# A change to a kernel

A Trainium2 kernel in raw Bass. Each change is traced through the code before it is run; then its result is given, and at the end why.

## The inputs

From the reference program:

~~~python
D_MODEL = 1024
BATCH = 1
SEQ = 512
DEPTH = 1
HEAD_DIM = 64
NSA_HEADS = 8
NSA_KV_HEADS = 2
NSA_REP = NSA_HEADS // NSA_KV_HEADS
CMP_LEN = 32
CMP_STRIDE = 16
CMP_HID = 256
SEL_LEN = 64
SEL_TOPN = 16
WINDOW = 512
SEL_FORCE = 1e4
MLA_HEADS = 8
Q_LORA = 256
KV_LORA = 128
QK_NOPE = 64
QK_ROPE = 32
V_DIM = 64
ROPE_THETA = 10000.0
N_BUCKETS = 32
MAX_DISTANCE = 2048
PEER_HEADS = 8
PEER_NKEYS = 128
PEER_EXPERTS = PEER_NKEYS * PEER_NKEYS
PEER_QDIM = 256
PEER_TOPK = 16
PEER_CHUNK = 128
Q_BLOCK = 128
EPS = 1e-6
NEG = -1e30
NSA_WIDTH = NSA_HEADS * HEAD_DIM
MLA_WIDTH = MLA_HEADS * V_DIM
KV_WIDTH = NSA_KV_HEADS * HEAD_DIM
IN_SIZES = (NSA_WIDTH,) + (KV_WIDTH,) * 6 + (3 * NSA_HEADS, Q_LORA, KV_LORA, QK_ROPE)
IN_TOTAL = NSA_WIDTH + 6 * KV_WIDTH + 3 * NSA_HEADS + Q_LORA + KV_LORA + QK_ROPE
kernel_name = "hymba_nsa_mla_peer_block"
_drawn_inputs = setup_inputs
def setup_inputs(seed: int = 0) -> dict:
    key = jax.random.key(seed)
    k = jax.random.split(key, 26)
    L = DEPTH
    def nrm(kk, shape, scale):
        return jax.random.normal(kk, shape, jnp.float32) * scale
    def gain(kk, shape):
        return 1.0 + 0.05 * jax.random.normal(kk, shape, jnp.float32)
    positions = (jnp.arange(SEQ, dtype=jnp.int32)[None, :]
                 + jax.random.randint(k[1], (BATCH, 1), 0, 4096, dtype=jnp.int32))
    return {
        "x": nrm(k[0], (BATCH, SEQ, D_MODEL), 1.0),
        "positions": positions,
        "norm1_g": gain(k[2], (L, D_MODEL)),
        "w_in": nrm(k[3], (L, D_MODEL, IN_TOTAL), D_MODEL ** -0.5),
        "cmp_pos": nrm(k[4], (L, CMP_LEN, HEAD_DIM), 0.1),
        "cmp_k_w1": nrm(k[5], (L, CMP_LEN * HEAD_DIM, CMP_HID), (CMP_LEN * HEAD_DIM) ** -0.5),
        "cmp_k_w2": nrm(k[6], (L, CMP_HID, HEAD_DIM), CMP_HID ** -0.5),
        "cmp_v_w1": nrm(k[7], (L, CMP_LEN * HEAD_DIM, CMP_HID), (CMP_LEN * HEAD_DIM) ** -0.5),
        "cmp_v_w2": nrm(k[8], (L, CMP_HID, HEAD_DIM), CMP_HID ** -0.5),
        "t5_bias": nrm(k[9], (N_BUCKETS, NSA_HEADS), 0.5),
        "q_norm_g": gain(k[10], (L, Q_LORA)),
        "w_q_up": nrm(k[11], (L, Q_LORA, MLA_HEADS * (QK_NOPE + QK_ROPE)), Q_LORA ** -0.5),
        "kv_norm_g": gain(k[12], (L, KV_LORA)),
        "w_kv_up": nrm(k[13], (L, KV_LORA, MLA_HEADS * (QK_NOPE + V_DIM)), KV_LORA ** -0.5),
        "grp_norm_nsa": gain(k[14], (L, NSA_WIDTH)),
        "grp_norm_mla": gain(k[15], (L, MLA_WIDTH)),
        "w_out": nrm(k[16], (L, NSA_WIDTH + MLA_WIDTH, D_MODEL), (NSA_WIDTH + MLA_WIDTH) ** -0.5),
        "norm2_g": gain(k[17], (L, D_MODEL)),
        "peer_wq": nrm(k[18], (L, D_MODEL, PEER_HEADS * PEER_QDIM), D_MODEL ** -0.5),
        "peer_keys1": nrm(k[19], (L, PEER_NKEYS, PEER_QDIM // 2), (PEER_QDIM // 2) ** -0.5),
        "peer_keys2": nrm(k[20], (L, PEER_NKEYS, PEER_QDIM // 2), (PEER_QDIM // 2) ** -0.5),
        "peer_u": nrm(k[21], (L, PEER_EXPERTS, D_MODEL), D_MODEL ** -0.5),
        "peer_v": nrm(k[22], (L, PEER_EXPERTS, D_MODEL), PEER_HEADS ** -0.5),
        "final_g": gain(k[23], (D_MODEL,)),
    }
def setup_inputs(seed=0):
    import zlib
    import numpy as np
    out = dict(_drawn_inputs(seed))
    spreads = {}
    factors = {}
    for name, (base, spread) in spreads.items():
        noise = np.random.default_rng([zlib.crc32(name.encode()), seed]).standard_normal(out[name].shape)
        drawn = base * np.exp(spread * noise) if base else spread * noise
        out[name] = jnp.asarray(drawn.astype(out[name].dtype))
    for name, factor in factors.items():
        out[name] = (out[name] * factor).astype(out[name].dtype)
    return out
~~~

## The kernel

This version passes the check below. Parts that the changes do not touch are left out, as marked.

~~~python
from contextlib import ExitStack
import numpy as np
import concourse.bass as bass
from concourse import mybir
F32 = mybir.dt.float32
F32R = mybir.dt.float32r
BF16 = mybir.dt.bfloat16
I32 = mybir.dt.int32
U32 = mybir.dt.uint32
ALU = mybir.AluOpType
ACT = mybir.ActivationFunctionType
X = mybir.AxisListType.X
P = 128
D = 1024
S = 512
# ... lines 16 to 18 left out
HEADS = 8
GROUPS = 2
NSA_W = HEADS * DH
CMP_LEN, CMP_STRIDE, CMP_HID = 32, 16, 256
# ... lines 23 to 26 left out
HALF = ROPE // 2
# ... lines 28 to 39 left out
NKEYS = 128
TOPK = 16
PH = 8
GT = QT - 1
DT = GT * P
SLOTS = PH * TOPK
# ... lines 46 to 52 left out
class Region:
    def __init__(self, nc, start, end):
        self.nc, self.at, self.end = nc, start, end
    def take(self, name, shape, dt=F32):
        size = int(np.prod(shape[1:])) * (2 if dt == BF16 else 4)
        tensor = self.nc.alloc_sbuf_tensor_at(name, shape, dt, offset=self.at)
        self.at += (size + 31) // 32 * 32
        assert self.at <= self.end, (name, self.at, self.end)
        return tensor
# ... lines 62 to 69 left out
def project(nc, io, m, psum):
    with ExitStack() as ctx:
        sb = m.scratch().take
        m.spent = []
        def sem(name):
            m.spent.append(ctx.enter_context(nc.semaphore(name)))
            return m.spent[-1]
        early = m.early()
        h_hi = early.take("hn_hi", [P, KD, S], F32R)
        h_lo = early.take("hn_lo", [P, KD, S], F32R)
        early = m.early()
        part = early.take("part", [P, 4, QT, HEADS, HALF])
# ... lines 82 to 129 left out
        step, red_ok, trig_ok, gate_e = sem("rope_step"), sem("red_ok"), sem("trig_ok"), sem("gate_e")
# ... lines 131 to 159 left out
        def _(pool):
# ... lines 161 to 167 left out
            pool.affine_select(out=m.mask[:, S - P:S], in_=m.mask[:, S - P:S], compare_op=ALU.is_ge, fill=NEG,
                               base=0, pattern=[[-1, P]], channel_multiplier=1)
            pool.affine_select(out=m.seen[:, :], in_=m.seen[:, :], compare_op=ALU.is_ge, fill=0.0,
                               base=-(CMP_LEN - 1), pattern=[[0, 1]], channel_multiplier=1).then_inc(ones_ok, 1)
# ... lines 172 to 277 left out
        def _(dve):
            chain = [0]
            def link(ins):
                chain[0] += 1
                ins.then_inc(step, 1)
                dve.wait_ge(step, chain[0])
# ... lines 284 to 362 left out
            def blocks():
                dve.wait_ge(pair_ok, 128)
                for c in range(2):
                    for g in range(GROUPS):
                        raw = pairs[:, c, g, :]
                        raw = bass.AP(tensor=raw.tensor, offset=raw.offset,
# ... lines 369 to 537 left out
def attend(nc, io, m, psum):
# ... lines 539 to 547 left out
    with ExitStack() as ctx:
        sb = m.scratch().take
        def sem(name):
            return ctx.enter_context(nc.semaphore(name))
# ... lines 552 to 555 left out
        top = sb("top", [P, n_units, 4])
# ... lines 557 to 706 left out
        def _(dve):
            chain = [0]
            def link(ins):
                chain[0] += 1
                ins.then_inc(c_step, 1)
                dve.wait_ge(c_step, chain[0])
            def factor(u):
                i, b, h = units[u]
                dve.wait_ge(e_ok, u + 1)
                gate = m.gate[:, i, :].rearrange("p (h b) -> p b h", b=3)
# ... lines 717 to 772 left out
def output(nc, io, m, psum):
    with ExitStack() as ctx:
        sb = m.scratch().take
        def sem(name):
            return ctx.enter_context(nc.semaphore(name))
# ... lines 778 to 871 left out
        def _(pe):
# ... lines 873 to 900 left out
            for t in range(QT):
                pe.wait_ge(y_dg, t + 1)
                for k in range(KD):
                    mm = pe.matmul(psum[:, k, t * P:(t + 1) * P], m.x[:, t, k * P:(k + 1) * P], scale[:, t, :],
                                   start=True, stop=True)
                    if t == QT - 1:
# ... lines 907 to 912 stand in the diff
class Chain:
    def __init__(self, dve, step, pause):
        self.dve, self.step, self.pause, self.n = dve, step, pause, 0
    def link(self, ins, before_max=False):
        self.n += 1
        ins.then_inc(self.step, 1)
# ... lines 919 to 950 stand in the diff
            return ctx.enter_context(nc.semaphore(name))
        raw, keys = m.wq_raw, m.keys
# ... lines 953 to 962 left out
        def _(pool):
            pool.tensor_tensor(m.h_raw[:, :, :], m.h_hi[:, :, 0:DT].bitcast(F32), m.h_lo[:, :, 0:DT].bitcast(F32),
                               ALU.add).then_inc(m.hraw_ok, 1)
# ... lines 966 to 992 left out
        def _(dve):
            def split(h, c):
                dve.wait_ge(hi_ok, 2 * h + 1 + c)
                dve.tensor_tensor(lo[:, c].rearrange("p k n -> p (k n)"), raw[:, c].rearrange("p k n -> p (k n)"),
                                  hi[:, c].rearrange("p k n -> p (k n)").bitcast(F32), ALU.subtract).then_inc(lo_ok, 1)
            def scores(h, c):
                dve.wait_ge(s_mm, 2 * h + 1 + c)
                for t in range(QT):
                    ins = dve.tensor_copy(peer_score(m, t, h, c), psum[:, 2 + c, t * P:(t + 1) * P])
                ins.then_inc(s_ok, 1)
            chain = Chain(dve, r_step, m.pause)
            split(0, 0)
            split(0, 1)
            for h in range(rounds):
                if h + 1 < rounds:
                    for c in range(2):
                        split(h + 1, c)
# ... lines 1010 to 1017 stand in the diff
                for c in range(2):
                    pe.wait_ge(lo_ok, 2 * h + 1 + c)
                    if not first:
# ... lines 1021 to 1034 left out
N_TILES = NKEYS
ROUNDS = N_TILES // 2
QUAD = 4
CHUNK = P
CHUNKS = DT // CHUNK
QUADS = CHUNK // QUAD
U_BUFS = 4
# ... lines 1042 to 1068 stand in the diff
    for (a, x), (b, y) in zip(points, points[1:]):
# ... lines 1070 to 1075 stand in the diff
    return sum(u_buf(j) == u_buf(i) for j in range(i + 1))
def u_before(i):
    return max((j for j in range(i) if u_buf(j) == u_buf(i)), default=None)
def experts(nc, io, m, psum):
    with ExitStack() as ctx:
        sb = m.scratch().take
        def sem(name):
            return ctx.enter_context(nc.semaphore(name))
# ... lines 1084 to 1088 left out
        lo_ok = sem("ulo_ok")
        a_out, w_out = m.a_out, m.w_out
        r_step, routed_ok, g_exp, g_norm, slot_mm, slots_ok = (
            sem("r_step"), sem("routed_ok"), sem("g_exp"), sem("g_norm"), sem("slot_mm"), sem("slots_ok"))
        hot_ok, is1_ok, w_mm, w_ok = sem("hot_ok"), sem("is1_ok"), sem("w_mm"), sem("w_ok")
        iota_ok = sem("iota_ok")
        eid_ok, dot_ok, sact_ok, coef_ok = sem("eid_ok"), sem("dot_ok"), sem("sact_ok"), sem("coef_ok")
        ug_in = [sem(f"ug_in{k}") for k in range(U_RING)]
        block = ctx.enter_context(nc.Block())
        own = slice(SLOTS, 2 * SLOTS)
        def raw(i):
# ... lines 1100 to 1102 left out
        def _(sp):
            def load(i):
                j = u_before(i)
                if j is not None and j < WHOLE:
                    sp.wait_ge(a_mm, j + 1)
                elif j is not None:
                    sp.wait_ge(lo_ok, j - WHOLE + 1)
                sp.dma_start(raw(i), io.uT[i]).then_inc(raw_in[u_buf(i)], 16)
            def store(i):
                sp.wait_ge(a_ok, i + 1)
                sp.dma_start(io.acts[i], act_out[:, i % 2, :]).then_inc(a_out[i % 2], 16)
            load(2)
            for i in range(N_TILES):
                if i + 3 < N_TILES:
                    load(i + 3)
                if i == N_TILES - 2:
                    for c in range(2):
                        sp.wait_ge(lo_ok, N_TILES - 6 + c - WHOLE + 1)
                        sp.dma_start(m.v_first[:, c, :, DT:S],
                                     io.v[c * P:(c + 1) * P, :].rearrange("p (k n) -> p k n", k=KD)
# ... lines 1123 to 1135 stand in the diff
            pool.wait_ge(eid_ok, 1)
            for s in range(SLOTS):
                k = s % U_RING
                if s >= U_RING:
                    pool.wait_ge(dot_ok, s - U_RING + 1)
# ... lines 1141 to 1144 left out
        def _(act):
            def split(i):
                act.wait_ge(raw_in[u_buf(i)], 16 * u_loads(i))
                act.activation(hi[:, i % 2], raw(i), ACT.Copy).then_inc(hi_ok, 1)
            def gelu(i):
# ... lines 1150 to 1152 left out
                act.activation(act_out[:, c, :], psum[:, c, 0:DT], ACT.Gelu).then_inc(a_ok, 1)
            def soften(n, first, count):
                act.wait_ge(routed_ok, n)
                cols = slice(first * SLOTS, (first + count) * SLOTS)
                act.activation(m.routed[:, 2, cols], m.routed[:, 2, cols], ACT.Exp).then_inc(g_exp, 1)
# ... lines 1158 to 1166 stand in the diff
                    split(i + 1)
# ... lines 1168 to 1190 stand in the diff
            link = chain.link
# ... lines 1192 to 1208 stand in the diff
                g3 = m.routed[:, 2, part * SLOTS:(part + 1) * SLOTS].rearrange("p (u k) -> p u k", k=TOPK)
                link(dve.tensor_reduce(m.gsum[:, 0, :], g3, X, ALU.add))
# ... lines 1211 to 1221 stand in the diff
                def twice(x):
                    return x.unsqueeze(2).to_broadcast([P, CHUNK, 2])
                for c in range(2):
                    dve.tensor_copy(m.slot_key[:, c], twice(psum[:, 4, c * P:(c + 1) * P]))
                src = psum[:, 4, 2 * P:3 * P]
                link(dve.tensor_copy(m.slot_gate[:, 0], twice(src)))
                for n in range(1, 3):
                    link(dve.tensor_tensor(m.slot_rest[:, :], src, m.slot_gate[:, n - 1, :, 0], ALU.subtract))
                    ins = dve.tensor_copy(m.slot_gate[:, n], twice(m.slot_rest[:, :]))
                    if n == 1:
                        link(ins)
                    src = m.slot_rest[:, :]
                ins.then_inc(slots_ok, 1)
                dve.wait_ge(slots_ok, ch + 1)
            def dot(s):
                k = s % U_RING
                dve.wait_ge(ug_in[k], 16 * (s // U_RING) + 16)
                dve.tensor_tensor_reduce(m.u_rows[:, k, :], m.u_rows[:, k, :], m.h_tok[:, :], 1.0, 0.0,
                                         ALU.mult, ALU.add, m.sdot[:, s:s + 1]).then_inc(dot_ok, 1)
            def rest(i):
                dve.wait_ge(hi_ok, i - WHOLE + 1)
                dve.tensor_tensor(lo[:, i % 2], raw(i), hi[:, i % 2].bitcast(F32), ALU.subtract).then_inc(lo_ok, 1)
            def hots(q):
                cols = slice(q % QUADS * QUAD, (q % QUADS + 1) * QUAD)
                if q >= 2:
                    dve.wait_ge(w_mm, q - 1)
                def each(x):
                    return x[:, cols, :].unsqueeze(2).to_broadcast([P, QUAD, NKEYS // 2, 2])
                def pairs(x):
                    return x.rearrange("p t (a b) -> p t a b", b=2)
                iota = m.iota_pairs[:, :, :].unsqueeze(1).to_broadcast([P, QUAD, NKEYS // 2, 2])
                dve.tensor_tensor(pairs(m.is1[:, q % 2]), iota, each(m.slot_key[:, 0]), ALU.is_equal
                                  ).then_inc(is1_ok, 1)
                dve.tensor_tensor(pairs(m.hot2[:, q % 2]), iota, each(m.slot_key[:, 1]), ALU.is_equal)
                dve.wait_ge(is1_ok, q + 1)
                for g in range(3):
                    ins = dve.tensor_tensor(pairs(m.hot1[:, q % 2, g]), pairs(m.is1[:, q % 2]), each(m.slot_gate[:, g]),
# ... lines 1259 to 1299 stand in the diff
        @block.tensor
        def _(pe):
            def tile(i):
                c = i % 2
                if i < WHOLE:
                    pe.wait_ge(raw_in[u_buf(i)], 16 * u_loads(i))
                else:
                    pe.wait_ge(lo_ok, i - WHOLE + 1)
                if i >= 2:
                    pe.wait_ge(a_ok, i - 1)
                if i < WHOLE:
                    for k in range(KD):
                        mm = pe.matmul(psum[:, c, 0:DT], raw(i)[:, k, :], m.h_raw[:, k, :], start=(k == 0), stop=(k == KD - 1))
                else:
                    mm = product3(pe, psum[:, c, 0:DT], hi[:, c], lo[:, c], m.h_hi[:, :, 0:DT], m.h_lo[:, :, 0:DT])
                mm.then_inc(a_mm, 1)
            def turn(ch):
                pe.wait_ge(g_norm, ch + 1)
                if ch:
                    pe.wait_ge(slots_ok, ch)
# ... lines 1320 to 1322 left out
            def gates(q):
                if q >= 2:
                    pe.wait_ge(w_ok, q - 1)
# ... lines 1326 to 1328 left out
                        mm = pe.matmul(psum[:, 2 + q % 2, j * P:(j + 1) * P], m.hot2[:, q % 2, j, :],
                                       m.hot1[:, q % 2, g, j, :], start=(g == 0), stop=(g == 2))
# ... lines 1331 to 1341 stand in the diff
        def sem(name):
# ... lines 1343 to 1349 stand in the diff
        stat = sb("fstat", [P, 4, QT])
# ... lines 1351 to 1362 stand in the diff
        vg_in = [sem(f"vg_in{k}") for k in range(V_RING)]
# ... lines 1364 to 1395 stand in the diff
            sp.wait_ge(f_out, 16 * QT)
        @block.gpsimd
        def _(pool):
# ... lines 1399 to 1405 left out
            for c in range(2):
                pool.wait_ge(vlo_ok[c], 1)
                pool.wait_ge(m.a_out[c], 16 * ROUNDS)
# ... lines 1409 to 1411 left out
        def _(act):
            def split(r, c, first=False):
# ... lines 1414 to 1417 left out
                else:
                    act.wait_ge(o_mm, 2 * r - 1 + c)
                    act.activation(hi[:, c, :], raw[:, c, :], ACT.Copy).then_inc(vhi_ok, 1)
                act.wait_ge(wa_ok, 2 * r + 1 + c)
                act.activation(wa_hi[:, c, :], wa[:, c, :], ACT.Copy).then_inc(wahi_ok, 1)
# ... lines 1423 to 1427 left out
            for i, t in enumerate(order):
# ... lines 1429 to 1431 left out
                else:
                    act.wait_ge(vlo_ok[0], ROUNDS)
                act.activation(junk, x2[:, t, :], ACT.Square, accum_out=stat[:, 0, t:t + 1]).then_inc(f_sq, 1)
                act.wait_ge(f_var, i + 1)
                act.activation(stat[:, 2, t:t + 1], stat[:, 1, t:t + 1], ACT.Sqrt).then_inc(f_std, 1)
        @block.vector
# ... lines 1438 to 1451 stand in the diff
                                  hi[:, c, :].bitcast(F32).rearrange("p (k n) -> p k n", k=KD), ALU.subtract
                                  ).then_inc(vlo_ok[c], 1)
# ... lines 1454 to 1456 left out
            def accumulate(s):
# ... lines 1458 to 1463 left out
                return dve.scalar_tensor_tensor(out=x2[:, GT, :], in0=v_rows[k][:, :], scalar=m.coef[:, s:s + 1],
                                                in1=x2[:, GT, :], op0=ALU.mult, op1=ALU.add)
            for j in range(N_TILES):
                weigh(j)
# ... lines 1468 to 1474 stand in the diff
                dve.tensor_tensor(xt, psum[:, 2 * t:2 * t + 2, :], xt, ALU.add).then_inc(f_add, 1)
            for i, t in enumerate(order):
# ... lines 1477 to 1484 left out
                dve.scalar_tensor_tensor(out=x2[:, t, :], in0=x2[:, t, :], scalar=stat[:, 3, t:t + 1], in1=fg[:, :],
                                         op0=ALU.mult, op1=ALU.mult).then_inc(f_ok, 1)
        @block.tensor
        def _(pe):
            def tile(r, c, first=False, last=False):
                pe.wait_ge(vlo_ok[c], r + 1)
                pe.wait_ge(walo_ok, 2 * r + 1 + c)
                for t in range(GT):
                    ts = slice(t * P, (t + 1) * P)
                    for b in range(2):
                        bs = slice(b * S, (b + 1) * S)
                        for n, (w, v) in enumerate(((wa_hi, hi), (wa_hi, lo), (wa_lo, hi))):
                            mm = pe.matmul(psum[:, 2 * t + b, :], w[:, c, ts], v[:, c, bs],
                                           start=(first and n == 0), stop=(last and n == 2), skip_group_check=True)
                    if last:
                        mm.then_inc(t_mm, 1)
                if not last:
                    mm.then_inc(o_mm, 1)
# ... lines 1503 to 1509 left out
def hymba_peer_layer(nc, io):
    KB = 1024
    m = Memory()
    base = (nc.sbuf_base + 63) // 64 * 64
    end = nc.sbuf_usable_end
    shared = base + 1 * KB + 64
    late = shared + 32 * KB
    rows = late + 16 * KB
# ... lines 1518 to 1524 stand in the diff
    m.x = Region(nc, rows, rest).take("x_rows", [P, QT, D])
    kept = Region(nc, rest, end)
# ... lines 1527 to 1534 left out
    m.gate = kept.take("gate", [P, QT, 3 * HEADS])
# ... lines 1536 to 1552 left out
    with ExitStack() as own:
# ... lines 1554 to 1561 left out
        m.scratch = lambda: Region(nc, kept.at, end)
        early = m.early()
# ... lines 1564 to 1566 left out
        m.scratch = lambda: Region(nc, attend_free, tail)
# ... lines 1568 to 1573 left out
        dense_at = late
        after = late + 2 * NKEYS * CHUNK * 4
        first = Region(nc, after, tail)
        m.h_tok = first.take("h_tok", [P, D])
        work = first.at
        m.wq_raw = first.take("wq_raw", [P, 2, KD, P])
        m.keys = first.take("keysT", [P, 2, NKEYS])
# ... lines 1581 to 1607 stand in the diff
        u_at = end // 32 * 32 - 8 * KB
        act_bytes, h_bytes = 2 * DT * 4, KD * DT * 4
        m.u_raw = Region(nc, u_at, end).take("u_raw", [P, 2, KD, P])
        m.hraw_ok = own.enter_context(nc.semaphore("hraw_ok"))
# ... lines 1612 to 1614 left out
        slots = Region(nc, work, u_at)
        m.eid = slots.take("eid", [P, SLOTS], U32)
        m.sdot = slots.take("sdot", [P, SLOTS])
        m.sact = m.sdot
# ... lines 1619 to 1622 left out
        m.iota_pairs = slots.take("iota_pairs", [P, NKEYS // 2, 2], BF16)
        m.is1 = slots.take("is1", [P, 2, QUAD, NKEYS], BF16)
        m.hot2 = slots.take("hot2", [P, 2, QUAD, NKEYS], BF16)
# ... lines 1626 to 1635 stand in the diff
        experts(nc, io, m, psum)
        m.scratch = lambda: Region(nc, kept_to, end)
# ... lines 1638 to 1646 left out
def layout(inputs):
# ... lines 1648 to 1658 left out
    q, kc, vc, ks, vs, kw, vw, gates, cq, ckv, kr = cuts
# ... lines 1660 to 1678 left out
        "w_out": tiles(a["w_out"][0]),
# ... lines 1680 to 1688 left out
class Dram:
    def __init__(self, nc, arrays):
# ... lines 1691 to 1693 left out
        def scratch(name, shape):
            return nc.dram_tensor(name, shape, F32, kind="Internal").ap()
# ... lines 1696 to 1710 left out
        self.w_out = given("w_out")
# ... lines 1712 to 1718 left out
        self.final_g = given("final_g")
        self.bias_rows = scratch("bias_rows", (HEADS, BIAS_L))
# ... lines 1721 to 1727 stand in the diff
    from concourse.bass_utils import run_bass_kernel_spmd
    arrays = layout(inputs)
# ... lines 1730 to 1733 left out
~~~

## The check

Each version is built for the chip and then run in the instruction-level simulator with its race detector on. The run must end, and the outputs must be finite and agree with the reference within bounds. A version can fail by a data race, a semaphore race, a deadlock, NaN or inf, wrong values, a read of memory that it has not written, or a refusal by the build. The simulator fills memory that was never written with NaN and refuses most reads of bytes that still belong to an earlier tile.

## Change 1, to the kernel above

~~~diff
--- before.py
+++ after.py
@@ -907,6 +907,10 @@
                         mm.then_inc(yT_mm, 1)
 LOW = -3.0e38
 ROUTE_STEPS = 4
+PAIRS = PH // 2
+LATE_PAIRS = 1
+WIDE_TO = TOPK + 7 * 8
+CANDS = WIDE_TO + 8
 def peer_score(m, t, h, c):
     part, at = {GT: (m.ps_early, 0), 0: (m.ps_early, 1), 1: (m.ps_late, 0), 2: (m.ps_late, 1)}[t]
     return part[:, (at * PH + h) * 2 + c, :]
@@ -919,32 +923,47 @@
         self.dve.wait_ge(self.step, self.n)
         if before_max:
             self.dve.memset(self.pause[:, :], 0.0)
-def route(dve, chain, m, t, h, step):
+def route(dve, chain, m, t, pair, step):
     link = chain.link
-    sides = (peer_score(m, t, h, 0), peer_score(m, t, h, 1))
+    heads = (2 * pair, 2 * pair + 1)
+    sides = [(n, h, c, 2 * n + c, peer_score(m, t, h, c)) for n, h in enumerate(heads) for c in range(2)]
     if step == 0:
-        dve.max(m.best[:, 0, 0:8], sides[0])
-        link(dve.max(m.best[:, 1, 0:8], sides[1]), True)
-        for c, x in enumerate(sides):
-            dve.max_index(m.where[:, c, h, 0:8], m.best[:, c, 0:8], x)
-            ins = dve.match_replace(m.cur2[:, c, :], m.best[:, c, 0:8], x, LOW)
+        for n, h, c, k, x in sides:
+            ins = dve.max(m.best[:, c, n, 0:8], x)
+        link(ins, True)
+        for n, h, c, k, x in sides:
+            dve.max_index(m.where[:, c, h, 0:8], m.best[:, c, n, 0:8], x)
+            ins = dve.match_replace(m.cur2[:, k, :], m.best[:, c, n, 0:8], x, LOW)
         link(ins, True)
     elif step == 1:
-        dve.max(m.best[:, 0, 8:16], m.cur2[:, 0, :])
-        link(dve.max(m.best[:, 1, 8:16], m.cur2[:, 1, :]), True)
-        for c in range(2):
-            ins = dve.max_index(m.where[:, c, h, 8:16], m.best[:, c, 8:16], m.cur2[:, c, :])
+        for n, h, c, k, x in sides:
+            ins = dve.max(m.best[:, c, n, 8:16], m.cur2[:, k, :])
+        link(ins, True)
+        for n, h, c, k, x in sides:
+            ins = dve.max_index(m.where[:, c, h, 8:16], m.best[:, c, n, 8:16], m.cur2[:, k, :])
         link(ins)
     elif step == 2:
-        link(dve.tensor_tensor(m.cand[:, :].rearrange("p (a b) -> p a b", a=TOPK),
-                               m.best[:, 0, :].unsqueeze(2).to_broadcast([P, TOPK, TOPK]),
-                               m.best[:, 1, :].unsqueeze(1).to_broadcast([P, TOPK, TOPK]), ALU.add), True)
-        link(dve.max(m.ctop[:, h, 0:8], m.cand[:, :]), True)
-        dve.max_index(m.cpos[:, h, 0:8], m.ctop[:, h, 0:8], m.cand[:, :])
-        link(dve.match_replace(m.cand2[:, :], m.ctop[:, h, 0:8], m.cand[:, :], LOW), True)
+        one, two = m.best[:, 0], m.best[:, 1]
+        dve.tensor_tensor(m.cand[:, :, 0:TOPK], one[:, :, 0:1].to_broadcast([P, 2, TOPK]), two, ALU.add)
+        dve.tensor_tensor(m.cand[:, :, TOPK:WIDE_TO].rearrange("p n (a b) -> p n a b", b=8),
+                          one[:, :, 1:8].unsqueeze(3).to_broadcast([P, 2, 7, 8]),
+                          two[:, :, 0:8].unsqueeze(2).to_broadcast([P, 2, 7, 8]), ALU.add)
+        link(dve.tensor_tensor(m.cand[:, :, WIDE_TO:CANDS], one[:, :, 8:TOPK],
+                               two[:, :, 0:1].to_broadcast([P, 2, 8]), ALU.add), True)
+        for n, h in enumerate(heads):
+            ins = dve.max(m.ctop[:, h, 0:8], m.cand[:, n, :])
+        link(ins, True)
+        for n, h in enumerate(heads):
+            dve.max_index(m.cpos[:, h, 0:8], m.ctop[:, h, 0:8], m.cand[:, n, :])
+            ins = dve.match_replace(m.cand2[:, n, :], m.ctop[:, h, 0:8], m.cand[:, n, :], LOW)
+        link(ins, True)
     else:
-        link(dve.max(m.ctop[:, h, 8:16], m.cand2[:, :]), True)
-        link(dve.max_index(m.cpos[:, h, 8:16], m.ctop[:, h, 8:16], m.cand2[:, :]), True)
+        for n, h in enumerate(heads):
+            ins = dve.max(m.ctop[:, h, 8:16], m.cand2[:, n, :])
+        link(ins, True)
+        for n, h in enumerate(heads):
+            ins = dve.max_index(m.cpos[:, h, 8:16], m.ctop[:, h, 8:16], m.cand2[:, n, :])
+        link(ins, True)
 def peer_scores(nc, io, m, psum):
     with ExitStack() as ctx:
         def sem(name):
@@ -1010,8 +1029,9 @@
                 for c in range(2):
                     scores(h, c)
                 dve.wait_ge(s_ok, 2 * h + 2)
-                for step in range(ROUTE_STEPS):
-                    route(dve, chain, m, GT, h, step)
+                if h % 2 and h // 2 < PAIRS - LATE_PAIRS:
+                    for step in range(ROUTE_STEPS):
+                        route(dve, chain, m, GT, h // 2, step)
         @block.tensor
         def _(pe):
             def turn(h, first):
@@ -1042,27 +1062,27 @@
 U_RING = 7
 V_RING = 5
 ORDER = (0, 2, 1)
-WHOLE = 64
-TURN_AT = (18, 68, 111)
-STRETCH = 40
-RESTS = (5, 10)
-TAIL_QUADS = 2
+WHOLE = 60
+PART = 32
+PARTS = CHUNK // PART
+PART_QUADS = PART // QUAD
+FIRST_QUAD = 17
+DENSER = 108
+SPARSER = 56
 EARLY_DOTS = 6
-DOTS_AT = ((TURN_AT[0], EARLY_DOTS), (TURN_AT[0] + STRETCH, 78), (TURN_AT[1], 80), (TURN_AT[1] + STRETCH - 2, SLOTS))
-STEPS_AT = (((TURN_AT[0], 0), (TURN_AT[0] + STRETCH - 4, PH * 4)),
-            ((TURN_AT[0] + STRETCH, 0), (TURN_AT[1] + 6, PH * 4)))
+DOTS_BY = 76
+def quad_tile(q):
+    if q < SPARSER:
+        return FIRST_QUAD + q * (DENSER - FIRST_QUAD) // SPARSER
+    return DENSER + (q - SPARSER) // 2
+TURN_AT = tuple(quad_tile(ch * QUADS) - 1 for ch in range(CHUNKS))
+DOTS_AT = ((TURN_AT[0], EARLY_DOTS), (WHOLE, DOTS_BY), (DENSER, SLOTS))
+STEPS_AT = (((TURN_AT[0], 0), (TURN_AT[1] - 4, PAIRS * ROUTE_STEPS)),
+            ((TURN_AT[1], 0), (TURN_AT[2] - 4, PAIRS * ROUTE_STEPS)))
 def chunk_at(ch):
     return (1, 0, 1)[ch]
 def quads_of(i):
-    for ch in range(2):
-        k = i - TURN_AT[ch]
-        if 1 <= k <= STRETCH:
-            g, k = divmod(k - 1, 10)
-            if k + 1 in RESTS:
-                return []
-            return [ch * QUADS + g * 8 + [j for j in range(10) if j + 1 not in RESTS].index(k)]
-    k = i - TURN_AT[2] - 1
-    return [2 * QUADS + k * TAIL_QUADS + b for b in range(TAIL_QUADS)] if k >= 0 else []
+    return [q for q in range(CHUNKS * QUADS) if quad_tile(q) == i]
 def due(points, i):
     if i <= points[0][0]:
         return points[0][1]
@@ -1070,6 +1090,8 @@
         if i <= b:
             return x + -(-(y - x) * (i - a) // (b - a))
     return points[-1][1]
+def gates_of(io, first, count):
+    return io.gates.rearrange("q b a t -> b q a t")[:, :, first:first + count, :]
 def u_buf(i):
     return i % U_BUFS if i < N_TILES - 4 else i % 2
 def u_loads(i):
@@ -1123,13 +1145,14 @@
                                      ).then_inc(m.v_in[c], 16)
                         sp.wait_ge(a_out[c], 16)
                         sp.wait_ge(dot_ok, SLOTS)
-                        sp.dma_start(m.acts_in[:, c, :], io.acts[c]).then_inc(m.ag_in[c], 16)
-                        sp.wait_ge(w_out, 32)
-                        sp.dma_start(m.gates_in[:, c, :], io.gates[c]).then_inc(m.ag_in[c], 16)
+                        sp.dma_start(m.acts_in[:, c, :], io.acts[c]).then_inc(m.a_in[c], 16)
+                    for part in range(PARTS):
+                        sp.wait_ge(w_out[part], 16)
+                    sp.dma_start(m.gates_in[:, :, :, :], gates_of(io, 0, 2)).then_inc(m.g_in[0], 16)
                 store(i)
         @block.gpsimd
         def _(pool):
-            pool.iota(m.iota[:, :], pattern=[[1, TOPK]], base=0, channel_multiplier=0,
+            pool.iota(m.iota[:, :, :], pattern=[[1, TOPK], [0, TOPK]], base=0, channel_multiplier=0,
                       allow_small_or_imprecise_dtypes=True).then_inc(iota_ok, 1)
             pool.iota(m.iota_pairs[:, :, :], pattern=[[2, NKEYS // 2], [1, 2]], base=0, channel_multiplier=0,
                       allow_small_or_imprecise_dtypes=True).then_inc(iota_ok, 1)
@@ -1158,9 +1181,13 @@
             def evict(q):
                 ch, n = divmod(q, QUADS)
                 act.wait_ge(w_mm, q + 1)
-                act.activation(m.dense[:, chunk_at(ORDER[ch]), :, n * QUAD:(n + 1) * QUAD].rearrange("p a t -> p t a"),
+                part, j = divmod(n, PART_QUADS)
+                if ch == 1 and j == 0:
+                    act.wait_ge(w_out[part], 16)
+                if ch == 2 and n == 2 * PART_QUADS:
+                    act.wait_ge(dot_ok, SLOTS)
+                act.activation(m.dense[:, chunk_at(ORDER[ch]), part, :, j * QUAD:(j + 1) * QUAD].rearrange("p a t -> p t a"),
                                psum[:, 2 + q % 2, :].rearrange("p (t a) -> p t a", t=QUAD), ACT.Copy).then_inc(w_ok, 1)
-            half = NKEYS // 2
             for i in range(N_TILES):
                 act.wait_ge(a_mm, i + 1)
                 if i == WHOLE - 1:
@@ -1168,23 +1195,18 @@
                 if WHOLE - 1 <= i < N_TILES - 2:
                     split(i + 2)
                 gelu(i)
-                if i == TURN_AT[0] - 1:
+                if i == TURN_AT[0] - 3:
                     soften(2, 0, 2)
-                if i in (TURN_AT[1] - 1, TURN_AT[2] - 1):
-                    soften(2 + TURN_AT.index(i + 1), 1, 1)
-                if i == TURN_AT[1]:
-                    act.wait_ge(w_out, 32)
-                if i == TURN_AT[2]:
-                    act.wait_ge(dot_ok, SLOTS)
-                    act.wait_ge(slots_ok, CHUNKS)
-                    act.activation(m.sact[:, :], m.sdot[:, :], ACT.Gelu).then_inc(sact_ok, 1)
+                if i + 3 in TURN_AT[1:]:
+                    soften(2 + TURN_AT.index(i + 3), 1, 1)
                 for q in quads_of(i):
                     evict(q)
-                    if q == QUADS - 1:
-                        act.wait_ge(w_ok, QUADS)
-                        for b in range(2):
-                            act.dma_start(io.gates[b * half:(b + 1) * half, :, :].rearrange("a b t -> b a t"),
-                                          m.dense[:, chunk_at(0), b * half:(b + 1) * half, :]).then_inc(w_out, 16)
+                    if q < QUADS and (q + 1) % PART_QUADS == 0:
+                        part = q // PART_QUADS
+                        act.wait_ge(w_ok, q + 1)
+                        act.dma_start(io.gates[part], m.dense[:, chunk_at(ORDER[0]), part]).then_inc(w_out[part], 16)
+            act.wait_ge(dot_ok, SLOTS)
+            act.activation(m.sact[:, :], m.sdot[:, :], ACT.Gelu).then_inc(sact_ok, 1)
         @block.vector
         def _(dve):
             chain = Chain(dve, r_step, m.pause)
@@ -1192,17 +1214,34 @@
             def pick(part):
                 cpos = m.cpos[:, :, :].rearrange("p h k -> p (h k)")
                 cols = slice(part * SLOTS, (part + 1) * SLOTS)
-                dve.tensor_scalar(m.rc[:, 0, :], cpos, 4, None, ALU.logical_shift_right)
-                dve.tensor_copy(m.wheref[:, :, :, :], m.where[:, :, :, :])
-                link(dve.tensor_scalar(m.rc[:, 1, :], cpos, 15, None, ALU.bitwise_and))
+                row, col = m.rcf[:, 0, :], m.rcf[:, 1, :]
+                over, first, far, near = (m.decode[:, n, :] for n in range(4))
+                dve.tensor_scalar(m.rc[:, 0, :], cpos, 3, None, ALU.logical_shift_right)
+                dve.tensor_copy(m.wheref[:, :, :, :], m.where[:, :, :, :].rearrange("p c h k -> p c (h k)").unsqueeze(3
+                                ).to_broadcast([P, 2, SLOTS, 2]))
+                link(dve.tensor_scalar(m.rc[:, 1, :], cpos, 7, None, ALU.bitwise_and))
                 link(dve.tensor_copy(m.rcf[:, :, :], m.rc[:, :, :]))
+                dve.tensor_scalar(first, row, 1.0, 8.0, ALU.is_equal, ALU.mult)
+                dve.tensor_scalar(far, row, -1.0, 0.0, ALU.add, ALU.max)
+                link(dve.scalar_tensor_tensor(out=near, in0=row, scalar=8.0, in1=col, op0=ALU.mult, op1=ALU.add))
+                link(dve.tensor_scalar(over, near, -float(WIDE_TO), 0.0, ALU.add, ALU.max))
+                dve.tensor_tensor(m.rcb[:, 0, :], far, over, ALU.add)
+                link(dve.tensor_tensor(near, col, over, ALU.subtract))
+                link(dve.tensor_tensor(m.rcb[:, 1, :], near, first, ALU.add))
+                whole = m.pick[:, :, :, :].rearrange("p h a k -> p h (a k)")
+                paired = m.pick[:, :, :, :].rearrange("p h a (k two) -> p (h a) k two", two=2)
                 for c in range(2):
-                    link(dve.tensor_tensor(m.pick[:, :, :], m.rcf[:, c, :].unsqueeze(2).to_broadcast([P, SLOTS, TOPK]),
-                                           m.iota[:, :].unsqueeze(1).to_broadcast([P, SLOTS, TOPK]), ALU.is_equal))
-                    p4 = m.pick[:, :, :].rearrange("p (h k) a -> p h k a", h=PH)
-                    link(dve.tensor_tensor(p4, p4, m.wheref[:, c].unsqueeze(2).to_broadcast([P, PH, TOPK, TOPK]),
-                                           ALU.mult))
-                    link(dve.tensor_reduce(m.routed[:, c, cols], m.pick[:, :, :], X, ALU.add))
+                    link(dve.tensor_tensor(m.pick[:, :, :, :],
+                                           m.rcb[:, c, :].rearrange("p (h k) -> p h k", h=PH).unsqueeze(2
+                                           ).to_broadcast([P, PH, TOPK, TOPK]),
+                                           m.iota[:, :, :].unsqueeze(1).to_broadcast([P, PH, TOPK, TOPK]), ALU.is_equal))
+                    link(dve.tensor_tensor(paired, paired,
+                                           m.wheref[:, c].unsqueeze(2).to_broadcast([P, SLOTS, TOPK // 2, 2]), ALU.mult))
+                    for n in (8, 4, 2):
+                        link(dve.tensor_tensor(whole[:, :, 0:n * TOPK], whole[:, :, 0:n * TOPK],
+                                               whole[:, :, n * TOPK:2 * n * TOPK], ALU.add))
+                    link(dve.tensor_tensor(m.routed[:, c, cols].rearrange("p (h k) -> p h k", h=PH),
+                                           whole[:, :, 0:TOPK], whole[:, :, TOPK:2 * TOPK], ALU.add))
                 dve.tensor_tensor(m.routed[:, 2, cols].rearrange("p (h k) -> p h k", h=PH), m.ctop[:, :, :],
                                   m.ctop[:, :, 0:1].to_broadcast([P, PH, TOPK]), ALU.subtract).then_inc(routed_ok, 1)
             def normalise(part, out):
@@ -1211,11 +1250,12 @@
                 link(dve.reciprocal(m.gsum[:, 1, :], m.gsum[:, 0, :]))
                 return dve.tensor_tensor(out.rearrange("p (u k) -> p u k", k=TOPK), g3,
                                          m.gsum[:, 1, :].unsqueeze(2).to_broadcast([P, PH, TOPK]), ALU.mult)
-            def slots(ch):
+            def gate_rows(ch):
                 dve.wait_ge(g_exp, ch + 1)
                 normalise(1, m.routed[:, 2, own]).then_inc(g_norm, 1)
                 if ch == 0:
                     link(normalise(0, m.sgate[:, :]))
+            def slots(ch):
                 dve.wait_ge(slot_mm, ch + 1)
                 if ch:
                     dve.wait_ge(hot_ok, ch * QUADS)
@@ -1259,41 +1299,38 @@
                                             ALU.mult)
                 ins.then_inc(hot_ok, 1)
             dve.wait_ge(iota_ok, 2)
+            for pair in range(PAIRS - LATE_PAIRS, PAIRS):
+                for step in range(ROUTE_STEPS):
+                    route(dve, chain, m, GT, pair, step)
             pick(0)
             link(dve.scalar_tensor_tensor(out=m.eid[:, :], in0=m.routed[:, 0, 0:SLOTS], scalar=float(NKEYS),
                                           in1=m.routed[:, 1, 0:SLOTS], op0=ALU.mult, op1=ALU.add))
             dve.tensor_copy(m.pause[:, :], m.ctop[:, 0, 0:1]).then_inc(eid_ok, 1)
-            for h in range(PH):
+            for pair in range(PAIRS):
                 for step in range(ROUTE_STEPS):
-                    route(dve, chain, m, ORDER[0], h, step)
+                    route(dve, chain, m, ORDER[0], pair, step)
             pick(1)
             dve.wait_ge(m.htok_ok, 1)
             s, step = 0, [0, 0]
-            for i in range(TURN_AT[0], N_TILES):
-                if i == TURN_AT[0]:
-                    while s < EARLY_DOTS:
-                        dot(s)
-                        s += 1
-                if i <= TURN_AT[2]:
-                    for q in quads_of(i):
-                        hots(q)
+            for i in range(TURN_AT[0] - 1, N_TILES):
                 if i >= WHOLE:
                     rest(i)
-                if i > TURN_AT[2]:
-                    for q in quads_of(i):
-                        hots(q)
+                for q in quads_of(i):
+                    hots(q)
+                if i in TURN_AT:
+                    slots(TURN_AT.index(i))
                 for ch in range(2):
                     while step[ch] < due(STEPS_AT[ch], i):
                         route(dve, chain, m, ORDER[ch + 1], step[ch] // ROUTE_STEPS, step[ch] % ROUTE_STEPS)
                         step[ch] += 1
-                        if step[ch] == PH * ROUTE_STEPS:
+                        if step[ch] == PAIRS * ROUTE_STEPS:
                             pick(1)
-                while s < due(DOTS_AT, i):
+                while i >= TURN_AT[0] and s < due(DOTS_AT, i):
                     dot(s)
                     s += 1
-                if i in TURN_AT:
-                    slots(TURN_AT.index(i))
-            assert s == SLOTS and step == [PH * ROUTE_STEPS] * 2
+                if i + 1 in TURN_AT:
+                    gate_rows(TURN_AT.index(i + 1))
+            assert s == SLOTS and step == [PAIRS * ROUTE_STEPS] * 2
             dve.wait_ge(sact_ok, 1)
             dve.tensor_tensor(m.coef[:, :], m.sact[:, :], m.sgate[:, :], ALU.mult).then_inc(coef_ok, 1)
             dve.wait_ge(coef_ok, 1)
@@ -1331,11 +1368,17 @@
                 mm.then_inc(w_mm, 1)
             pe.wait_ge(m.hraw_ok, 1)
             for i in range(N_TILES):
-                tile(i)
                 if i in TURN_AT:
                     turn(TURN_AT.index(i))
+                tile(i)
                 for q in quads_of(i):
                     gates(q)
+GROUP = 4
+def group_of(j):
+    return (j + 2) // GROUP
+def group_tiles(g):
+    first = max(GROUP * g - 2, 0)
+    return first, min(GROUP * g + 2, N_TILES) - first
 def combine(nc, io, m, psum):
     with ExitStack() as ctx:
         sb = m.scratch().take
@@ -1343,7 +1386,7 @@
             return ctx.enter_context(nc.semaphore(name))
         hi = sb("v_hi", [P, 2, D], F32R)
         lo = sb("v_lo", [P, 2, D], F32R)
-        acts, gates = m.acts_in, m.gates_in
+        acts = m.acts_in
         wa = sb("wa", [P, 2, DT])
         wa_hi = sb("wa_hi", [P, 2, DT], F32R)
         wa_lo = sb("wa_lo", [P, 2, DT], F32R)
@@ -1351,12 +1394,14 @@
         raw = sb("v_raw", [P, 2, D])
         early = m.early()
         x2 = early.take("x2_back", [P, QT, D])
+        shared = early.at
         fg = early.take("final_gain", [P, D])
+        gates = Region(nc, shared, early.at).take("gates", [P, 2, PARTS, GROUP, PART])
         v_rows = [early.take(f"v_rows{k}", [P, D]) for k in range(3)]
         v_rows += [sb(f"v_rows{k}", [P, D]) for k in range(3, V_RING)]
         junk = raw[:, 0, :]
         v_in, x2_in = m.v_in, sem("x2_in")
-        ag_in = m.ag_in
+        a_in, g_in = m.a_in, m.g_in
         vhi_ok, wa_ok, wahi_ok, walo_ok, o_mm = (
             sem("vhi_ok"), sem("wa_ok"), sem("wahi_ok"), sem("walo_ok"), sem("o2_mm"))
         vlo_ok = [sem("vlo_ok0"), sem("vlo_ok1")]
@@ -1364,32 +1409,36 @@
         acc_ok = sem("acc_ok")
         t_mm, f_add, f_sq, f_var, f_std, f_rs, f_ok, f_out = (
             sem("tile_mm"), sem("f_add"), sem("f_sq"), sem("f_var"), sem("f_std"), sem("f_rs"), sem("f_ok"), sem("f_out"))
-        rest_in = sem("rest_in")
+        rest_in, fg_in = sem("rest_in"), sem("fg_in")
         block = ctx.enter_context(nc.Block())
         order = [GT] + list(range(GT))
         x2_dram = io.x2.rearrange("(t p) d -> p t d", p=P)
         @block.sync
         def _(sp):
-            def load(r, c):
-                sp.wait_ge(vlo_ok[c], r)
-                sp.dma_start(raw[:, c, :], io.v[bass.ds((2 * r + c) * P, P), :]).then_inc(v_in[c], 16)
-                sp.wait_ge(wa_ok, 2 * r - 1 + c)
-                sp.dma_start(acts[:, c, :], io.acts[bass.ds(2 * r + c, 1)].rearrange("o p n -> p (o n)")
-                             ).then_inc(ag_in[c], 16)
-                sp.dma_start(gates[:, c, :], io.gates[bass.ds(2 * r + c, 1)].rearrange("o p n -> p (o n)")
-                             ).then_inc(ag_in[c], 16)
+            def load(j):
+                c = j % 2
+                sp.wait_ge(vlo_ok[c], j // 2)
+                sp.dma_start(raw[:, c, :], io.v[j * P:(j + 1) * P, :]).then_inc(v_in[c], 16)
+                sp.wait_ge(wa_ok, j - 1)
+                sp.dma_start(acts[:, c, :], io.acts[j]).then_inc(a_in[c], 16)
+            def load_gates(g):
+                first, count = group_tiles(g)
+                if g >= 3:
+                    sp.wait_ge(wa_ok, sum(group_tiles(g - 2)))
+                sp.dma_start(gates[:, g % 2, :, 0:count, :], gates_of(io, first, count)).then_inc(g_in[g % 2], 16)
+            load_gates(1)
             sp.wait_ge(vlo_ok[0], 1)
             sp.dma_start(x2[:, GT, :], x2_dram[:, GT, :]).then_inc(x2_in, 16)
             for c in range(2):
                 sp.wait_ge(m.a_out[c], 16 * ROUNDS)
-            with sp.Fori(1, ROUNDS // 2) as r:
-                for c in range(2):
-                    load(r, c)
-            sp.dma_start(x2[:, 0:GT, :], x2_dram[:, 0:GT, :]).then_inc(rest_in, 16)
-            sp.dma_start(fg[:, :], io.final_g.partition_broadcast(P)).then_inc(rest_in, 16)
-            with sp.Fori(ROUNDS // 2, ROUNDS) as r:
-                for c in range(2):
-                    load(r, c)
+            for j in range(2, N_TILES):
+                load(j)
+                if j % GROUP == 0:
+                    load_gates(j // GROUP + 1)
+                if j == N_TILES // 2:
+                    sp.dma_start(x2[:, 0:GT, :], x2_dram[:, 0:GT, :]).then_inc(rest_in, 16)
+            sp.wait_ge(wa_ok, N_TILES)
+            sp.dma_start(fg[:, :], io.final_g.partition_broadcast(P)).then_inc(fg_in, 16)
             for i, t in enumerate(order):
                 sp.wait_ge(f_ok, i + 1)
                 sp.dma_start(io.out.rearrange("(t p) d -> t p d", p=P)[t], x2[:, t, :]).then_inc(f_out, 16)
@@ -1438,14 +1487,18 @@
         def _(dve):
             def weigh(j):
                 c = j % 2
-                dve.wait_ge(ag_in[c], 32 * (j // 2) + 32)
+                g = group_of(j)
+                dve.wait_ge(a_in[c], 16 * (j // 2) + 16)
+                dve.wait_ge(g_in[g % 2], 16 * (g // 2) + 16)
+                gate = m.gates_in[:, :, j, :] if g == 0 else gates[:, g % 2, :, j - group_tiles(g)[0], :]
                 if j >= 2:
                     dve.wait_ge(walo_ok, j - 1)
                     dve.wait_ge(wahi_ok, j - 1)
-                dve.tensor_tensor(wa[:, c, 0:CHUNK], acts[:, c, 0:CHUNK], gates[:, c, :], ALU.mult)
-                dve.tensor_tensor(wa[:, c, CHUNK:DT].rearrange("p (o t) -> p o t", o=2),
-                                  acts[:, c, CHUNK:DT].rearrange("p (o t) -> p o t", o=2), m.dense[:, :, j, :],
-                                  ALU.mult).then_inc(wa_ok, 1)
+                dve.tensor_tensor(wa[:, c, 0:CHUNK].rearrange("p (q t) -> p q t", t=PART),
+                                  acts[:, c, 0:CHUNK].rearrange("p (q t) -> p q t", t=PART), gate, ALU.mult)
+                dve.tensor_tensor(wa[:, c, CHUNK:DT].rearrange("p (o q t) -> p o q t", o=2, t=PART),
+                                  acts[:, c, CHUNK:DT].rearrange("p (o q t) -> p o q t", o=2, t=PART),
+                                  m.dense[:, :, :, j, :], ALU.mult).then_inc(wa_ok, 1)
                 dve.wait_ge(vhi_ok, j + 1)
                 src = m.v_first[:, c, :, DT:S] if j < 2 else raw[:, c, :].rearrange("p (k n) -> p k n", k=KD)
                 dve.tensor_tensor(lo[:, c, :].rearrange("p (k n) -> p k n", k=KD), src,
@@ -1468,7 +1521,8 @@
                 if j:
                     accumulate(j - 1).then_inc(acc_ok, 1)
             accumulate(SLOTS - 1).then_inc(f_add, 1)
-            dve.wait_ge(rest_in, 32)
+            dve.wait_ge(rest_in, 16)
+            dve.wait_ge(fg_in, 16)
             def add(t):
                 dve.wait_ge(t_mm, t + 1)
                 xt = x2[:, t, :].rearrange("p (b n) -> p b n", b=2)
@@ -1518,7 +1572,6 @@
     rest = rows + 16 * KB
     top = Region(nc, base, shared)
     m.eye = top.take("eye", [P, P])
-    m.iota = top.take("iota", [P, TOPK])
     m.sgate = top.take("sgate", [P, SLOTS])
     m.early = lambda: Region(nc, shared, late)
     m.late = lambda: Region(nc, late, rows)
@@ -1581,27 +1634,32 @@
         m.htok_ok = own.enter_context(nc.semaphore("htok_ok"))
         m.scratch = lambda: Region(nc, rest, after)
         output(nc, io, m, psum)
-        m.dense = Region(nc, dense_at, after).take("dense", [P, 2, NKEYS, CHUNK])
-        before = Region(nc, dense_at, dense_at + 64 * KB)
-        m.u_rows = before.take("u_rows", [P, U_RING, D])
+        m.dense = Region(nc, dense_at, after).take("dense", [P, 2, PARTS, NKEYS, PART])
+        before = Region(nc, dense_at, dense_at + 32 * KB)
         m.ps_late = before.take("ps_late", [P, 2 * PH * 2, NKEYS])
-        asked = Region(nc, dense_at, dense_at + U_RING * 4 * KB)
+        rows_at = dense_at + 32 * KB
+        fetched = Region(nc, rows_at, dense_at + 64 * KB)
+        m.u_rows = fetched.take("u_rows", [P, U_RING, D])
+        m.pick = fetched.take("pick", [P, PH, TOPK, TOPK], BF16)
+        asked = Region(nc, rows_at, rows_at + U_RING * 4 * KB)
         m.wq_hi = asked.take("wq_hi", [P, 2, KD, P], F32R)
         m.wq_lo = asked.take("wq_lo", [P, 2, KD, P], F32R)
         m.qp = asked.take("qp", [P, 2, S])
         m.ps_early = Region(nc, dense_at + 64 * KB, after).take("ps_early", [P, 2 * PH * 2, NKEYS])
-        m.cur2 = before.take("cur2", [P, 2, NKEYS])
-        m.best = before.take("best", [P, 2, TOPK])
+        m.cur2 = before.take("cur2", [P, 4, NKEYS])
+        m.best = before.take("best", [P, 2, 2, TOPK])
         m.where = before.take("where", [P, 2, PH, TOPK], U32)
-        m.wheref = before.take("wheref", [P, 2, PH, TOPK])
-        m.cand = before.take("cand", [P, TOPK * TOPK])
-        m.cand2 = before.take("cand2", [P, TOPK * TOPK])
+        m.wheref = before.take("wheref", [P, 2, SLOTS, 2], BF16)
+        m.cand = before.take("cand", [P, 2, CANDS])
+        m.cand2 = before.take("cand2", [P, 2, CANDS])
         m.ctop = before.take("ctop", [P, PH, TOPK])
         m.cpos = before.take("cpos", [P, PH, TOPK], U32)
         m.rc = before.take("rc", [P, 2, SLOTS], U32)
         m.rcf = before.take("rcf", [P, 2, SLOTS])
+        m.decode = before.take("decode", [P, 4, SLOTS])
+        m.rcb = before.take("rcb", [P, 2, SLOTS], BF16)
+        m.iota = before.take("iota", [P, TOPK, TOPK], BF16)
         m.pause = before.take("pause", [P, 1])
-        m.pick = before.take("pick", [P, SLOTS, TOPK])
         m.gsum = before.take("gsum", [P, 2, PH])
         m.routed = before.take("routed", [P, 3, 2 * SLOTS])
         m.slot_rest = before.take("slot_rest", [P, P])
@@ -1626,10 +1684,11 @@
         m.hot1 = slots.take("hot1", [P, 2, 3, QUAD, NKEYS], BF16)
         ahead = Region(nc, after, work)
         m.acts_in = ahead.take("acts_in", [P, 2, DT])
-        m.gates_in = ahead.take("gates_in", [P, 2, CHUNK])
+        m.gates_in = ahead.take("gates_in", [P, PARTS, 2, PART])
         m.a_out = [own.enter_context(nc.semaphore("a_out0")), own.enter_context(nc.semaphore("a_out1"))]
-        m.w_out = own.enter_context(nc.semaphore("w_out"))
-        m.ag_in = [own.enter_context(nc.semaphore("ag_in0")), own.enter_context(nc.semaphore("ag_in1"))]
+        m.w_out = [own.enter_context(nc.semaphore(f"w_out{part}")) for part in range(PARTS)]
+        m.a_in = [own.enter_context(nc.semaphore("a_in0")), own.enter_context(nc.semaphore("a_in1"))]
+        m.g_in = [own.enter_context(nc.semaphore("g_in0")), own.enter_context(nc.semaphore("g_in1"))]
         m.v_in = [own.enter_context(nc.semaphore("v_in0")), own.enter_context(nc.semaphore("v_in1"))]
         assert slots.at <= u_at - act_bytes - 16 * KB
         m.scratch = lambda: Region(nc, u_at - act_bytes - 16 * KB, u_at)
@@ -1721,7 +1780,7 @@
         self.bias_rep = scratch("bias_rep", (P, HEADS * BIAS_L))
         self.x2 = scratch("x2", (S, D))
         self.acts = scratch("acts", (NKEYS, P, DT))
-        self.gates = scratch("gates", (NKEYS, P, CHUNK))
+        self.gates = scratch("gates", (PARTS, P, NKEYS, PART))
         self.out = nc.dram_tensor("out", (S, D), F32, kind="ExternalOutput").ap()
 def kernel(**inputs):
     import concourse.bacc as bacc
~~~

### Trace

1. Hunks in order.
 - Constants: `PAIRS`, `LATE_PAIRS`, `CANDS = 80`.
 - `route` handles two heads per call and uses 80 candidates instead of 256.
 - `peer_scores` routes only pairs 0 to 2.
 - The schedule uses `quad_tile`, `TURN_AT`, `DOTS_AT`, `STEPS_AT`, `quads_of`; `gates_of` is new.
 - The SP preload uses `a_in`, `g_in`, `w_out[part]`; `iota` becomes 16x16 bf16.
 - `evict` writes `dense` by part; ACT stores parts of gates and runs the last Gelu after the loop.
 - `pick` decodes positions and sums by a bf16 tree; `slots` is split into `gate_rows` and `slots`.
 - PE runs `turn` before `tile`.
 - `combine` has grouped gates that share the bytes of `fg`, unrolled loads and `fg_in`.
 - The SBUF layout and the DRAM shape of `gates` change.

2. Do 80 candidates suffice? A pair (a,b) can be in the top 16 only if (a+1)(b+1) <= 16. Row 0 has 16 columns, rows 1 to 7 have 8, rows 8 to 15 have 1. Row 1 needs b <= 7 and row 8 needs b <= 0, so all are covered.
 Decode: p=9 has row 1, col 1; `first`=8 gives (0,9). p=16 has row 2, `far`=1, col 0. p=71 gives row 8, `far`=7, col 7. p=79 has row 9, col 7, `over`=7, which gives 8+7=15 and col 0. All are right. The reader of `near` follows a `link`, and so does its rewriting.

3. Is the bf16 tree exact? `iota[a,k]=a`, and one a matches per (h,k). `paired` is [P,128,8,2], against `wheref[:, c]` broadcast over the same shape, with index h*16+a. Values reach 127, which bf16 holds, and the adds see one nonzero. Halves 128, 64, 32 and 16 sum over a. This closes.

4. Does `before` fit 32768 bytes? `ps_late` 16384, `cur2` 2048, `best` 256, `where` 1024, `wheref` 1024, `cand` and `cand2` 1280, `ctop` and `cpos` 1024, `rc` and `rcf` 2048, `decode` 2048, `rcb` 512, `iota` 512, `pause` 32, `gsum` 64, `routed` 3072, `slot_rest` 512. The total is 31840, which fits. `fetched` is 28672 + 4096 = 32768, exactly the limit and allowed by `<=`. `asked` takes 20480 of 28672.

5. Does the new schedule deadlock? `quad_tile(0)`=17, `quad_tile(31)`=67, `quad_tile(32)`=69, `quad_tile(64)`=112, `quad_tile(95)`=127, so `TURN_AT`=(16,68,111).
 First turn: ACT softens at 13 on `routed_ok` 2, DVE `gate_rows(0)` runs at i=15, PE `turn(0)` precedes tile 16, and DVE `slots(0)` runs at 16.
 Middle: `STEPS_AT` ends at 64, ACT softens at 65, `gate_rows(1)` runs at 67 after `rest(67)`, whose split ACT issued at 65. PE tile 68 needs `lo_ok` 9, given by `rest(68)` ahead of `slots(1)`.
 Last: at i=111 `hots(62)` and `hots(63)` need `w_mm` 61 and 62. These are gates 60 and 61 at tile 110, before `turn(2)`. No cycle appears.

6. Does `evict` overwrite live bytes? Chunks 0 and 1 go to `dense[:, 1]`, over `ps_early`, whose last reader is the route of `ORDER[0]` before the loop. Chunk 1 waits on `w_out[part]` before each 16 KiB part. Chunk 2 goes to `dense[:, 0]`: part 0 over `ps_late`, part 1 over the routing buffers. It comes behind `w_mm`, hence `hot_ok`, hence `slots(2)` and all routing. Parts 2 and 3 cover `u_rows` and `pick`; `if ch == 2 and n == 2 * PART_QUADS` waits for `dot_ok` 128, due at tile 108. This closes.

7. Are the group counts right? Groups are {0,1}, {2..5}, ..., {126,127}, numbered 0 to 32. `load_gates(2)` comes at j=4 and `load_gates(32)` at j=124. Group 3 waits for `wa_ok` 6, past group 1's last tile 5. `g_in[0]` is 16 for group 0 and 32 for group 2; `load(4)` has seen `wa_ok` 3 before group 2 is issued, so no two increments on it are open together. `fg` waits for `wa_ok` 128 before it overwrites `gates`.

8. Are the new bytes of `gates` free when `load_gates(1)` is issued? `early` starts at `shared`: `x2_back` takes 0 to 16 KiB, and `gates` lies at 16 to 20 KiB, where `fg` lies. Group 1 uses slot 1, 2048 to 4096 within it, so bytes 18432 to 20480 of `early`. The call is SP's first instruction in the block and has no wait: `g >= 3` is false.

9. Who else uses those bytes? `m.v_first[:, c, :, DT:S]` holds rows of v for tiles 0 and 1. It is read in this block by `weigh`: `src = m.v_first[:, c, :, DT:S] if j < 2`. Its definition is left out. The slice DT:S of a [P,2,KD,S] shape is 32 KiB in all, loaded in `experts` while PE reads only `h_hi` and `h_lo` columns 0:DT. That matches an alias over `m.h_hi`/`m.h_lo`, both taken from `early`, which they fill exactly.
 The printed waits agree. `x2[:, GT, :]` at 12 to 16 KiB waits for `vlo_ok[0]` 1, the end of c=0's half. The Pool side, which gathers into `v_rows` at 20 to 32 KiB, waits for both `vlo_ok[c]`.

10. Do the bytes meet under that alias? For c=1, k=1, the columns 384 to 511 lie at 16384 + 2048 + 1536 = 19968 to 20480. Slot 1 of `gates`, q=3, lies at 16384 + 2048 + 3*512 = 19968 to 20480. They are the same 512 bytes.

11. Does anything order the two? DVE subtracts from `v_first[:, 1]` in tile 1, after the `vhi_ok` wait of `weigh(1)`, and then raises `vlo_ok[1]`. SP waits on neither `vlo_ok[1]` nor `v_in[1]` before `load_gates(1)`. The wait that follows is for `vlo_ok[0]`, and it is issued later. The preload of `v_first[:, 1]` is itself a DMA, and the Trainium skill's page on DMA says two DMAs on one queue are not ordered and only the full completion count is. A block boundary does not help, since the reading happens inside this block. The former code touched `fg` only halfway through the loop, behind `vlo_ok[1]`.

12. Weighing: routing, decode, space, schedule and the `dense` overwrites hold. The fault to expect is the early write of group 1's gates over tile 1's v rows. It is unordered on every schedule, so the race detector should report it before values are compared. The remaining doubt is the unprinted placement of `v_first`, which the waits on `vlo_ok` strongly support.

Verdict before the run: it fails with a data race (chance of passing: 12 in 100).

### Result

The version failed with a data race.

~~~text
RaceCondition: Single-core race (core 0)
WRITE(gates_12850) without proper synchronization with prior op WRITE(v_first_4365) that updates v_in1 to 16, but this WRITE only waited on v_in1 >= 0. Both are SDMA packets (numbered per (queue, engine) ring, over the whole run, in the order their producers registered them): prior is packets on HWDGE queue of SP (qSPDynamicHW) engines 0,1,2,3,4,5,6,7,8,9,10,11,12,13,14,15 (#319 on engine 0); current is packets on HWDGE queue of SP (qSPDynamicHW) engines 0,1,2,3,4,5,6,7,8,9,10,11,12,13,14,15 (#324 on engine 0): same ring (engine 0), but no packet from #319 up to (not including) #324 carries DM [cut]
Prior Instruction I-5889 :  SP DMACopy wait:S[ulo_ok]>=64 out=[dt.float32@v_first_4365_set+4480:[[8192, 128], [512, 8], [1, 128]]] in=[dt.float32@v_set+131072:[[128, 1024], [1, 1], [1, 128]]] queue=qSPDynamicHW mode=Copy oob_is_err=True cce_op=AluOpType.bypass single_packet=False ant_dge_precooked=False  update:S[v_in1]+=16
Current Instruction I-12859 :  SP DMACopy out=[dt.float32@gates_12850_set+512:[[1024, 128], [128, 4], [1, 128]]] in=[dt.float32@gates_set+64:[[4096, 128], [524288, 4], [1, 128]]] queue=qSPDynamicHW mode=Copy oob_is_err=True cce_op=AluOpType.bypass single_packet=False ant_dge_precooked=True  update:S[g_in1]+=16
~~~

## Trying a fix

Step 11 found it: prior I-5889 writes `v_first_4365` at +4480, c=1, raising `v_in1`; current I-12859, `load_gates(1)`, writes `gates_12850` at +512, slot 1. The ring explanation is cut. The issue must wait for `vlo_ok[1]` 1, placed behind the `x2` load, which needs only `vlo_ok[0]`.

~~~diff
--- before.py
+++ after.py
@@ -1427,7 +1427,8 @@
                     sp.wait_ge(wa_ok, sum(group_tiles(g - 2)))
                 sp.dma_start(gates[:, g % 2, :, 0:count, :], gates_of(io, first, count)).then_inc(g_in[g % 2], 16)
-            load_gates(1)
             sp.wait_ge(vlo_ok[0], 1)
             sp.dma_start(x2[:, GT, :], x2_dram[:, GT, :]).then_inc(x2_in, 16)
+            sp.wait_ge(vlo_ok[1], 1)
+            load_gates(1)
             for c in range(2):
                 sp.wait_ge(m.a_out[c], 16 * ROUNDS)
~~~

`vlo_ok[1]` 1 follows the reads of `v_first` for tile 1 and, through them, its load. `weigh(1)` needs only group 0, so the wait cannot form a cycle, and group 1 is still issued before `load(2)`. Counts and space stay the same; later groups come behind `load(3)`, which already waits for `vlo_ok[1]`. The remaining risk is a second fault in the regrouped gates or the bf16 routing that this race hid. Chance of passing: 85 in 100.

The patched version passed the check.

The pass confirms that the wait for `vlo_ok[1]` was missing and that no second fault shows in the simulator; the patched version was not run on a chip. The patch cures the fault, because the wait follows tile 1's last use of `v_first`. It gives up issuing group 1's gates ahead of that use. That `x2` needs only `vlo_ok[0]` rests on the left-out placement of `v_first`. No other printed place needs mending.

## Why change 1 failed

A write after an earlier write is not ordered even within one ring, and nothing is ordered across engines; the Trainium skill's DMA page makes the full completion count the order to rely on. Before the change, the gates used `m.gates_in`, and `fg` was loaded only behind loads that had waited on both `vlo_ok[c]`. On a chip, gates landing before tile 1's subtraction would corrupt at least the low part of v (not run).

The trace in hindsight. The forecast before the run was right, and by the real cause. Steps 8 to 11 decided it. Step 9 is false in "The slice DT:S of a [P,2,KD,S] shape is 32 KiB in all": the whole shape is 32 KiB per partition, while the slice is 2 * 8 * 128 * 4 = 8192 bytes. Step 10's addresses do not use that figure. Step 9 also rested on the unprinted placement of `v_first`; the report shows that the two writes overlap and fits the inferred placement, but does not print it. The passing run of the patched version supports the closures of steps 2 to 7 in the simulator.

To carry over. When a prefetch moves to the head of a block and its buffer is placed on shared bytes, compute its byte range against that of the earlier tenant, and require that the DMA be ordered (here by a wait before its issue) after the last read and the last write of the bytes it touches.
